# A change to a kernel

A Trainium2 kernel in Tile. Each change is traced through the code before it is run; then its result is given, and at the end why.

## The reference

~~~python
import numpy as np
def setup_inputs():
    B, S, D = (16, 2048, 1024)
    return {'x': np.random.randn(B, S, D).astype(np.float32), 'w': np.random.randn(D, D).astype(np.float32), 'decay': (0.9 * np.random.rand(D) + 0.05).astype(np.float32)}
def reference(x, w, decay):
    B, S, D = x.shape
    xw = x @ w
    out = np.zeros_like(xw)
    out[:, 0, :] = xw[:, 0, :].copy()
    for t in range(1, S):
        out[:, t, :] = decay[None, :] * out[:, t - 1, :] + xw[:, t, :]
    return out.astype(np.float32)
import numpy as _np_drawn
_drawn = setup_inputs
def setup_inputs():
    _np_drawn.random.seed(47498954)
    return _drawn()
~~~

## The kernel

This version passes the check below.

~~~python
import dataclasses
from contextlib import ExitStack
import concourse.bass as bass
import concourse.tile as tile
from concourse import mybir
from concourse._compat import with_exitstack
from concourse.masks import make_identity
FP32 = mybir.dt.float32
BF16 = mybir.dt.bfloat16
ALU = mybir.AluOpType
def _ap(ap_obj: bass.AP, new_ap, extra_offset=0):
    return dataclasses.replace(
        ap_obj,
        ap=[list(p) for p in new_ap],
        offset=ap_obj.offset + extra_offset,
    )
@with_exitstack
def kernel_body(
    ctx: ExitStack,
    tc: tile.TileContext,
    x: bass.AP,
    w: bass.AP,
    decay: bass.AP,
    out: bass.AP,
):
    nc = tc.nc
    pin = tc.keep_in_program_order
    B, S, D = x.shape
    assert w.shape == (D, D)
    NQ = 4
    P = 32
    CQ = D // NQ
    K = CQ // P
    M = K // 2
    TL = 512
    NJ = TL // P
    NC = S // TL
    R = K // 2
    CH = D // 2
    CR = CH // NQ
    const = ctx.enter_context(tc.tile_pool(name="const", bufs=1))
    sb = ctx.enter_context(tc.tile_pool(name="sb", bufs=1))
    psp = ctx.enter_context(tc.tile_pool(name="psp", bufs=1, space=bass.MemoryType.PSUM))
    turns = {}
    def ring(pool, name, count, shape, dtype=FP32):
        i = turns[name] = turns.get(name, -1) + 1
        return pool.tile(shape, dtype, name=f"{name}{i % count}")
    def quad(q):
        return slice(q * P, (q + 1) * P)
    chunks = [(b, c * TL) for b in range(B) for c in range(NC)]
    nch = len(chunks)
    groups = [[c, c + 1] for c in range(0, nch, 2)]
    for g in groups:
        assert chunks[g[0]][0] == chunks[g[1]][0]
    dec = const.tile([128, K], FP32, name="dec")
    squares = [const.tile([128, K], FP32, name="squares")]
    wsb = const.tile([128, K, K, NQ, P], BF16, name="wsb")
    wcols = wsb.rearrange("p k (h r) q i -> p k h q r i", h=2)
    def ot_tile(nj):
        return ring(sb, "ot", 4, [128, nj, CR])
    xb_of = {}
    xw_of = {}
    xt_of = {}
    def load(c, q, j0=0, j1=NJ):
        b, t0 = chunks[c]
        if c not in xb_of:
            xb_of[c] = ring(sb, "xb", 3, [128, NJ, CQ], BF16)
        pin(nc.gpsimd.dma_start(
            out=xb_of[c][quad(q), j0:j1],
            in_=_ap(x, [[D, P], [P * D, j1 - j0], [1, CQ]],
                    (b * S + t0 + j0 * P) * D + q * CQ)))
    def turn(c, j0=0, j1=NJ, m0=0, m1=M):
        if c not in xw_of:
            xw_of[c] = ring(sb, "xw", 2, [128, M, NJ, P, 2], BF16)
        src = xb_of[c][:, j0:j1].rearrange("p j c -> p (j c)").bitcast(FP32)
        dst = xw_of[c].rearrange("p m j i e -> p (m j i e)").bitcast(FP32)
        pin(nc.vector.transpose(
            out=dst.rearrange("p (m j i) -> p j m i", m=M, i=P)[:, j0:j1, m0:m1],
            in_=src.rearrange("p (j m c) -> p j m c", m=M, c=P)[:, :, m0:m1]))
    def part(c, copy, m0, m1, j0=0, j1=NJ):
        if c not in xt_of:
            xt_of[c] = ring(sb, "xt", 5, [128, M, 2, TL], BF16)
        src = xw_of[c][:, m0:m1, j0:j1].rearrange("p m j i e -> p m e (j i)")
        pin(copy(out=xt_of[c][:, m0:m1, :, j0 * P:j1 * P], in_=src))
    def matmul(ps, n, k, xt, t0=0, t1=TL, start=0, pairs=None):
        if pairs is None:
            rhs = xt[:, k // 2, k % 2, t0:t1]
        else:
            rhs = pairs[:, k // 2, t0 // P:t1 // P, :, k % 2].rearrange("p j i -> p (j i)")
        lhs = wsb[:, k, n].rearrange("p q i -> p (q i)")
        pin(nc.tensor.matmul(
            out=ps[:, t0:t1] if ps.shape[1] >= t1 else ps,
            lhsT=lhs,
            rhs=rhs,
            start=(k == 0 and t0 == start),
            stop=(k == K - 1),
        ))
    last = {}
    class Tile:
        def __init__(self, g, n, ps, outlets):
            self.b, self.t0 = chunks[g[0]]
            self.T = TL * len(g)
            self.n, self.ps, self.outlets = n, ps, outlets
            self.paired = n % R != R - 1
            if len(tiles) in flips or len(tiles) - len(slots) in flips:
                self.paired = not self.paired
            self.turn = len(tiles)
            self.lot = sum(t.paired for t in tiles)
            self.prev = None if self.t0 == 0 else last[n]
            if self.t0 + self.T < S:
                last[n] = const.tile([128, 1], FP32, name=f"keep{n}", bufs=2)
                self.keep = last[n]
            else:
                self.keep = None
        @property
        def so(self):
            if not hasattr(self, "held"):
                self.held = sb.tile([128, 2 * TL + 2], FP32, name=f"so{self.turn % 4}")
            return self.held
        def decayed(self, src):
            h = ring(sb, "h", 4, [128, TL])[:, 0:self.T // 2]
            pin(nc.scalar.activation(
                out=h, in_=src, func=mybir.ActivationFunctionType.Copy,
                scale=dec[:, self.n:self.n + 1]))
            return h
        def pair(self):
            if self.paired:
                self.copy()
                self.odd()
                self.zero()
                self.join()
        def copy(self):
            self.xs = sb.tile([128, 2 * TL], FP32, name=f"xs{self.lot % 3}")[:, 0:self.T]
            pin(nc.scalar.copy(out=self.xs, in_=self.ps))
        def odd(self):
            self.g = self.decayed(self.ps[:, 0:self.T:2])
        def zero(self):
            if self.prev is None:
                pin(nc.gpsimd.memset(self.so[:, 1:2], 0.0))
            else:
                pin(nc.scalar.copy(out=self.so[:, 1:2], in_=self.prev))
        def join(self):
            odds = self.xs[:, 1:self.T:2]
            pin(nc.gpsimd.tensor_tensor(out=odds, in0=self.g, in1=odds, op=ALU.add))
        def scan(self):
            T, n, so = self.T, self.n, self.so
            if self.paired:
                pin(nc.vector.tensor_tensor_scan(
                    out=so[:, 3:T + 2:2],
                    data0=squares[-1][:, n:n + 1].to_broadcast([128, T // 2]),
                    data1=self.xs[:, 1:T:2],
                    initial=0.0 if self.prev is None else self.prev,
                    op0=ALU.mult,
                    op1=ALU.add,
                ))
            else:
                parts = self.ps if isinstance(self.ps, tuple) else (self.ps,)
                size = T // len(parts)
                for i, ps in enumerate(parts):
                    self.run(ps, i * size, size)
        def run(self, ps, t, size):
            n, so = self.n, self.so
            if t:
                before = so[:, t + 1:t + 2]
            else:
                before = 0.0 if self.prev is None else self.prev
            pin(nc.vector.tensor_tensor_scan(
                out=so[:, t + 2:t + 2 + size],
                data0=dec[:, n:n + 1].to_broadcast([128, size]),
                data1=ps,
                initial=before,
                op0=ALU.mult,
                op1=ALU.add,
            ))
        def scan_half(self, half):
            size = self.T // 2
            self.run(self.ps[half], half * size, size)
        def complete(self):
            if self.paired:
                self.even()
                self.fill()
            if self.keep is not None:
                self.save()
        def even(self):
            self.h = self.decayed(self.so[:, 1:self.T + 1:2])
        def fill(self):
            T = self.T
            pin(nc.gpsimd.tensor_tensor(
                out=self.so[:, 2:T + 2:2], in0=self.h, in1=self.xs[:, 0:T:2], op=ALU.add))
        def save(self):
            pin(nc.scalar.copy(out=self.keep, in_=self.so[:, self.T + 1:self.T + 2]))
        def back(self, half=None):
            n, c0 = self.n, self.n % R * P
            for outlet in self.outlets:
                if half not in (None, outlet.half):
                    continue
                t0, nj = outlet.t0, outlet.nj
                pin(nc.vector.transpose(
                    out=outlet.ot[:, :, c0:c0 + P],
                    in_=self.so[:, 2 + t0:2 + t0 + nj * P].rearrange(
                        "p (i t) -> p i t", t=P)))
                outlet.missing.remove(n)
                if not outlet.missing:
                    outlet.store(self.b, self.t0)
    class Outlet:
        def __init__(self, ns, nj, half=0, queues=(nc.sync,), pieces=1):
            self.pieces = pieces
            self.ns, self.missing, self.half = ns, set(ns), half
            self.nj, self.t0, self.queues = nj, half * nj * P, queues
            self.ot = ot_tile(nj)
        def store(self, b, t0):
            n0 = self.ns[0]
            c0 = n0 % R * P
            size = len(self.ns) * P
            nj = self.nj // self.pieces
            for j in range(0, self.nj, nj):
                for i, q in enumerate((0, 2, 1, 3)):
                    pin(self.queues[i % len(self.queues)].dma_start(
                        out=_ap(out, [[D, P], [P * D, nj], [1, size]],
                                (b * S + t0 + self.t0 + j * P) * D
                                + n0 // R * CH + q * CR + c0),
                        in_=self.ot[quad(q), j:j + nj, c0:c0 + size]))
    room = [ot_tile(2 * NJ).rearrange("p j c -> p (j c)") for _ in range(2)]
    size = M * CH
    stage = {(0, 0): room[0][:, 0:size],
             (0, 1): room[0][:, size:size * 3 // 2].bitcast(BF16),
             (1, 0): room[1][:, 0:size // 2].bitcast(BF16),
             (1, 1): room[1][:, size // 2:size].bitcast(BF16)}
    def load_w(queues, h, e):
        for i, q in enumerate((0, 2, 1, 3)):
            pin(queues[i % len(queues)].dma_start(
                out=stage[h, e][quad(q)].rearrange("p (m d) -> p m d", m=M),
                in_=_ap(w, [[2 * D, P], [2 * P * D, M], [1, CH]],
                        (q * CQ + e) * D + h * CH)))
    def settle(h, e, m, copy):
        src = stage[h, e][:, m * CH:(m + 1) * CH]
        pin(copy(out=wcols[:, 2 * m + e, h],
                 in_=src.rearrange("p (q r i) -> p q r i", q=NQ, r=R)))
    idle = const.tile([128, TL], BF16, name="idle")
    spare = ring(psp, "spare", 1, [128, TL])
    rows = const.tile([128, 2, P], FP32, name="rows")
    touch = const.tile([128, 1], BF16, name="touch")
    load_w((nc.sync, nc.scalar), 0, 0)
    pin(nc.vector.memset(idle, 0.0))
    pin(nc.vector.memset(rows, 0.0))
    pin(nc.scalar.copy(out=touch, in_=idle[:, 0:1]))
    gates = [const.tile([128, 128], BF16, name=f"gate{q}") for q in range(NQ)]
    for gate in gates:
        pin(nc.vector.memset(gate, 0.0))
    def spin(count, by):
        for _ in range(count):
            pin(nc.tensor.matmul(out=spare, lhsT=by, rhs=idle, start=True, stop=True))
    spin(22, idle[:, 0:128])
    H = NJ // 2
    halves = ((0, H), (H, NJ))
    for q in range(NQ):
        pin(nc.sync.dma_start(
            out=rows[q * P:q * P + R],
            in_=_ap(decay, [[P, R], [CH, 2], [1, P]], q * CR)))
    cols = const.tile([128, 2, P], FP32, name="cols")
    def load_half(i):
        for q in range(NQ):
            load(i // 2, q, *halves[i % 2])
    def spin_on(q):
        pin(nc.scalar.copy(out=gates[q][quad(q), 0:1], in_=xb_of[0][quad(q), 0, 0:1]))
        spin(3 if q < NQ - 1 else 2, gates[q])
    def load_part(i):
        load_w((nc.gpsimd,), *((0, 1), (1, 0), (1, 1))[i])
    def part_one(i, copy):
        part(i // 8, copy, i % 4, i % 4 + 1, *halves[i // 4 % 2])
    def settle_one(i, copy):
        settle(i // 8, i // 4 % 2, i % 4, copy)
    def decays(i):
        pin(nc.vector.transpose(out=cols, in_=rows))
        pin(nc.vector.tensor_copy(
            out=dec.rearrange("p (h r) -> p h r", h=2), in_=cols[:, :, 0:R]))
        square(0)
    def square(i):
        pin(nc.vector.tensor_tensor(
            out=squares[-1][:, 0:K], in0=dec, in1=dec, op=ALU.mult))
    def square_again(i):
        squares.append(ring(psp, "spare1", 1, [128, TL]))
        pin(nc.scalar.copy(out=squares[1][:, 0:K], in_=squares[0]))
    ident = const.tile([128, 128], FP32, name="ident")
    def identity(i):
        pin(nc.gpsimd.memset(ident, 0.0))
        pin(nc.gpsimd.affine_select(
            out=ident, in_=ident, compare_op=ALU.not_equal, fill=1.0, base=0,
            pattern=[[-1, 128]], channel_multiplier=1))
    def ending(i):
        b, t0 = chunks[-1]
        nb = TL // 128
        pts = [ring(psp, name, count, [128, R, 128])
               for name, count in (("spare1", 1), ("ps", 3), ("ps", 3), ("spare", 1))]
        wides = [ring(sb, *spot, [128, NQ, R, P])
                 for spot in (("xb", 3), ("xb", 3), ("xb", 3), ("h", 4))]
        def cross(blocks, rs):
            for i in blocks:
                for r in rs:
                    t = 2 + i * 128
                    pin(nc.tensor.transpose(
                        out=pts[i][:, r], in_=tiles[r - R].so[:, t:t + 128], identity=ident))
        def leave(i, copy):
            pin(copy(out=wides[i].rearrange("p q r i -> p r q i"),
                     in_=pts[i].rearrange("p r (q i) -> p r q i", q=NQ)))
            pin(nc.sync.dma_start(
                out=_ap(out, [[D, 128], [1, CH]], (b * S + t0 + i * 128) * D + CH),
                in_=wides[i].rearrange("p q r i -> p (q r i)")))
        cross((0,), range(R))
        cross((1,), range(R))
        cross((2, 3), range(R - 1))
        cross((2, 3), (R - 1,))
        for i in range(nb):
            leave(i, (nc.scalar.copy, nc.vector.tensor_copy)[i % 2])
    slots = [(g, n) for g in groups[:-1] for n in range(K)]
    slots += [([c], n) for c in groups[-1] for n in range(K)]
    tiles = []
    def turn_and_load(c):
        turn(c)
        if 2 <= c < nch - 3:
            loads.extend((c + 3, q) for q in range(NQ))
    loads = [(c, q) for c in (2, 3, 4) for q in range(NQ)]
    deeds = {
        "P": lambda s: tiles[s % len(slots)].pair(),
        "S": lambda s: tiles[s % len(slots)].scan(),
        "C": lambda s: tiles[s % len(slots)].complete(),
        "B": lambda s: tiles[s % len(slots)].back(),
        "T": turn_and_load,
        "X": lambda c: part(c, nc.scalar.copy, 0, 2),
        "Y": lambda c: part(c, nc.scalar.copy, 2, M),
        "x": lambda c: part(c, nc.vector.tensor_copy, 0, 2),
        "y": lambda c: part(c, nc.vector.tensor_copy, 2, M),
        "W": lambda i: settle_one(i, nc.vector.tensor_copy),
        "w": lambda i: settle_one(i, nc.scalar.copy),
        "M": load_half,
        "U": load_part,
        "E": lambda i: turn(i // 8, *halves[i // 4 % 2], i % 4, i % 4 + 1),
        "F": lambda i: part_one(i, nc.vector.tensor_copy),
        "G": lambda i: part_one(i, nc.scalar.copy),
        "K": spin_on,
        "D": decays,
        "d": square_again,
        "I": identity,
        "V": ending,
        "p": lambda s: tiles[s % len(slots)].copy(),
        "g": lambda s: tiles[s % len(slots)].odd(),
        "z": lambda s: tiles[s % len(slots)].zero(),
        "j": lambda s: tiles[s % len(slots)].join(),
        "a": lambda s: tiles[s % len(slots)].scan_half(0),
        "b": lambda s: tiles[s % len(slots)].scan_half(1),
        "h": lambda s: tiles[s % len(slots)].even(),
        "c": lambda s: tiles[s % len(slots)].fill(),
        "k": lambda s: tiles[s % len(slots)].save(),
        "L": lambda i: load(*loads.pop(0)) if loads else None,
    }
    agenda = {
        -99: "M0 M1 U0 M2 M3 U1 U2 w0 W1 w2 W3 K0 K1 K2 K3 E0 E1 G0 E2 G1 E3 F2 G3 E4 E5 G4 E6 G5 E7 F6 G7 W4 w5 W6 W7 D E8 E9 G8 E10 G9 E11 F10 G11 E12 L E13 G12 L E14 G13 E15 L F14 G15",
        0: "p0 z0 W8 W9 W10 W11",
        1: "g0",
        2: "L S1 L",
        3: "p2 z2 L g2 j0 S3 w12 w13 L w14 L w15 k1",
        4: "j2 B1 d k3",
        5: "p4 L S0 L g4 S2 L k0 h0 j4 B3 h2",
        6: "k2 c0 T2 c2 p5 g5 B0 L X2 L",
        7: "B2 L L Y2 T3 L z4 z5 j5 p6 S4 z6 L g6 L X3 S5 j6 S7 Y3 L S6 h4 k7 k5 c4 k4 h5 B7",
        8: "",
        9: "k6 h6 c5 B4",
        10: "p8 g8 c6 T4 z8 p9 j8 g9 B5 X4",
        11: "L j9 B6 p10 S8 L z9 z10 g10 S9 h8",
        12: "j10 Y4 S11 L c8 h9 T5 c9",
        13: "p12 L g12 B9 j12 X5 S10 L",
        14: "Y5 B8 L B11 h10 z12 c10 S13",
        15: "p14 L g14 S12 j14 T6 h12 L",
        16: "p15 c12 g15 B10 L X6 j15 B12",
        17: "z14 Y6 S14 L B13 z15 h14 S15 p16 z16 c14",
        18: "g16 T7 L h15 j16 p17 g17 B14 z17 c15 X7",
        19: "S16 j17 p18 B15 L g18 L S17 k16 h16 z18 j18",
        20: "Y7 S19 L c16 k17 h17 T8 k19 L c17",
        21: "p20 g20 L S18 X8 j20 B17 B19",
        22: "L h18 p21 c18 B16 k18 g21 B18 Y8 z20 L j21 S20",
        23: "p22 z21 z22 S21 L h20 g22 T9 c20 h21",
        24: "k21 k20 j22 S23 X9 L c21 Y9 B20 L",
        25: "B23 k23 p24 B21 g24 z24 j24 S22 z25",
        26: "p25 T10 k22 h22 g25 c22 S24 X10 j25",
        27: "B22 p26 S25 g26 z26 Y10 j26",
        28: "S27 h25 h24 c25 S26 c24",
        29: "B27 h26 c26 T11 p28 g28 j28 B24",
        30: "p29 B25 g29 z28 j29 S28 z29 S29",
        31: "h28 p30 c28 B26 g30 h29 B28 j30 z30",
        32: "c29 S31 S30 h30 B29 c30 p32 g32 z32 j32 B30 B31 L L",
        33: "p33 g33 z33 j33 S32 h32 c32 k32 L L",
        -20: "z-20",
        -19: "p-20 g-20",
        -18: "j-20 S-19 S-20 k-19 B-19",
        -17: "h-20 k-20 c-20 S-18 k-18",
        -16: "I S-17 B-20 p-16 g-16 j-16",
        -15: "z-15 k-17 B-18 z-16",
        -14: "p-15 g-15 z-14 j-15 B-17",
        -13: "p-14 S-16 g-14 j-14 S-15 h-16 k-16 c-16",
        -12: "S-13 h-15 k-15 c-15 S-14 k-13",
        -11: "p-12 B-13 h-14 B-15 g-12 c-14 k-14 B-16",
        -10: "j-12 B-14 z-12 S-12 z-10 S-11",
        -9: "p-10 k-12 g-10 h-12 B-11 j-10 k-11",
        -8: "S-9 c-12 S-10 k-9",
        -7: "z-7 B-12 h-10 k-10 B-9 c-10 S-8",
        -6: "p-7 g-7 j-7 B-10 B-8",
        -5: "S-7 S-6 h-7 c-7",
        -4: "z-4 S-5 B-7",
        -3: "p-4 B-6 g-4 B-5 j-4",
        -2: "S-3 S-4",
        -1: "S-2 h-4 c-4 a-1 b-1 V",
    }
    flips = (1, 13, 15, -19, -18, -11, -8, -6, -3, -2)
    later = {}
    begun = {"T": 12, "X": 11, "Y": 11}
    for c in range(5, nch):
        first = c // 2 * K
        ahead = (7, 6, 4) if c % 2 else (11, 10, 8)
        for letter, a in zip("TXY", ahead):
            if c >= begun[letter]:
                later.setdefault(first - a, []).append(f"{letter}{c}")
    def usual(s):
        paired = [t.paired for t in tiles]
        do = [f"P{s}"] if paired[s] else []
        if paired[s - 1]:
            do.append(f"S{s - 1}")
        if not paired[s]:
            do.append(f"S{s}")
        do.append(f"C{s - 1}")
        if paired[s - 2]:
            do.append(f"B{s - 2}")
        if not paired[s - 1]:
            do.append(f"B{s - 1}")
        return do + later.get(s, []) + ["L"] * (2 if len(loads) > NQ else 1)
    def rest(s):
        do = [f"S{s - 1}"] if tiles[s - 1].paired else []
        do.append(f"C{s - 1}")
        if tiles[s - 2].paired:
            do.append(f"B{s - 2}")
        return do + [f"B{s - 1}"] + later.get(s, []) + ["L"] * len(loads)
    def perform(do):
        for deed in do:
            deeds[deed[0]](int(deed[1:] or 0))
    perform(agenda[-99].split())
    spares = [spare] + [ring(psp, "spare1", 1, [128, TL])]
    for step, (g, n) in enumerate(slots):
        T = TL * len(g)
        left = step - len(slots)
        if n % R == 0:
            ns, nj = range(n, n + R), T // P
            outlets = [Outlet(ns, nj)]
        if left == -R:
            outlets = []
        if step == 0:
            heads = [ring(psp, "ps", 3, [128, T]) for _ in range(3)]
            firsts = [ps[:, 0:TL] for ps in heads] + [spares[0]]
            seconds = [ps[:, TL:T] for ps in heads] + [spares[1]]
            for j0, j1 in halves:
                for k in range(0, K, 2):
                    for i in range(R):
                        matmul(firsts[i], i, k, xt_of[0], j0 * P, j1 * P, pairs=xw_of[0])
            for k in range(1, K, 2):
                for i in range(R):
                    matmul(firsts[i], i, k, xt_of[0])
            for k0 in range(0, K, 2):
                for i in range(R):
                    for k in (k0, k0 + 1):
                        matmul(seconds[i], i, k, xt_of[1], 0, H * P,
                               pairs=xw_of[1] if k0 < 4 else None)
            for i in range(R):
                for k in range(K):
                    matmul(seconds[i], i, k, xt_of[1], H * P, TL, H * P,
                           pairs=xw_of[1] if i < 2 else None)
        if step < R:
            ps = heads[n] if n < 3 else tuple(spares)
        else:
            if step == K + 1:
                ps = nexts
            elif len(g) == 2 or n % R < 3:
                ps = ring(psp, "ps", 3, [128, T])
            else:
                ps = ring(psp, "spare", 1, [128, TL])
            todo = [(k, l) for k in range(K) for l in range(len(g))]
            if step < K:
                todo.sort(key=lambda kl: kl[0] % 2)
            elif step == K:
                todo = []
                nexts = ring(psp, "ps", 3, [128, T])
                for l in range(len(g)):
                    for i, both in enumerate((ps, nexts)):
                        for k in range(K):
                            matmul(both[:, l * TL:(l + 1) * TL], n + i, k, xt_of.get(g[l]),
                                   pairs=xw_of[g[l]] if g[l] in (3,) else None)
            elif step == K + 1:
                todo = []
            if left == -1:
                ps = tuple(both[:, t:t + TL // 2] for t, both in zip(
                    (0, TL // 2), (ps, ring(psp, "ps", 3, [128, TL]))))
                for t, half in zip((0, TL // 2), ps):
                    for k in range(K):
                        matmul(half, n, k, xt_of[g[0]], t, t + TL // 2, t)
                todo = []
            for k, l in todo:
                matmul(ps[:, l * TL:(l + 1) * TL], n, k, xt_of[g[l]])
        tiles.append(Tile(g, n, ps, outlets))
        do = agenda.get(step, agenda.get(left) if left >= -20 else None)
        if do is None:
            do = usual(step)
        else:
            do = do.split()
            if left == -20:
                do = rest(step) + do
        perform(do)
    assert not loads
_INS = ['x', 'w', 'decay']
_OUTS = [((16, 2048, 1024), 'float32')]
def kernel(**inputs):
    import numpy as _np
    import concourse.bacc as _bacc
    import concourse.tile as _tile
    from concourse import mybir as _mybir
    from concourse.bass_utils import run_bass_kernel_spmd as _run
    nc = _bacc.Bacc("TRN2", target_bir_lowering=False, num_devices=1)
    arrays, args = {}, []
    for name in _INS:
        a = _np.ascontiguousarray(inputs[name])
        if a.dtype.kind in "iu":
            a = a.astype(_np.int64)
        arrays[f"in_{name}_dram"] = a
        args.append(nc.dram_tensor(f"in_{name}_dram", a.shape, _mybir.dt.from_np(a.dtype), kind="ExternalInput").ap())
    for i, (shape, dtype) in enumerate(_OUTS):
        dt = _mybir.dt.from_np(_np.dtype(dtype))
        args.append(nc.dram_tensor(f"out_{i}_dram", shape, dt, kind="ExternalOutput").ap())
    with _tile.TileContext(nc) as tc:
        kernel_body(tc, *args)
    r = _run(nc, [arrays], core_ids=[0])
    got = tuple(r.results[0][f"out_{i}_dram"] for i in range(len(_OUTS)))
    return got[0]
~~~

## The check

Each version is built for the chip and then run in the instruction-level simulator with its race detector on. The run must end, and the outputs must be finite and agree with the reference within bounds. A version can fail by a data race, a semaphore race, a deadlock, NaN or inf, wrong values, a read of memory that it has not written, or a refusal by the build. The simulator fills memory that was never written with NaN and refuses most reads of bytes that still belong to an earlier tile. Tile gives a tile its slot at its first write; tiles of one tag take their slots in the order in which the code first writes them, while other ready work may be reordered; a deadlock over slots is found when the kernel is built. The race detector takes semaphore waits and drains, with what follows from them, as order. Queue order serves between TensorE's matmuls and transposes, except in the row-tile case below; on another engine it does not order a compute instruction's write after an earlier compute instruction's read, whatever the distance. It also counts as data races, when nothing orders them, two engines on one PSUM bank and 32-partition quadrant, reads included; two matmuls from different row tiles of one tiling mode into one bank and quadrant; and two Pool instructions in which different Q7 cores both read or both write the same 16 partitions, the cores being counted from each operand's start partition. A wait on an engine's compute instruction covers its earlier compute instructions. Most reads of SBUF or PSUM bytes last written under another tensor's name are refused, padding included.

## Change 1, to the kernel above

~~~diff
--- before.py
+++ after.py
@@ -203,23 +203,22 @@
                 if not outlet.missing:
                     outlet.store(self.b, self.t0)
     class Outlet:
-        def __init__(self, ns, nj, half=0, queues=(nc.sync,), pieces=1):
-            self.pieces = pieces
+        def __init__(self, ns, nj, half=0, shared=False):
             self.ns, self.missing, self.half = ns, set(ns), half
-            self.nj, self.t0, self.queues = nj, half * nj * P, queues
+            self.nj, self.t0, self.shared = nj, half * nj * P, shared
             self.ot = ot_tile(nj)
         def store(self, b, t0):
+            self.b, self.at = b, t0 + self.t0
+            self.send(nc.sync, (0, 1) if self.shared else (0, 2, 1, 3))
+        def send(self, queue, quads):
             n0 = self.ns[0]
             c0 = n0 % R * P
             size = len(self.ns) * P
-            nj = self.nj // self.pieces
-            for j in range(0, self.nj, nj):
-                for i, q in enumerate((0, 2, 1, 3)):
-                    pin(self.queues[i % len(self.queues)].dma_start(
-                        out=_ap(out, [[D, P], [P * D, nj], [1, size]],
-                                (b * S + t0 + self.t0 + j * P) * D
-                                + n0 // R * CH + q * CR + c0),
-                        in_=self.ot[quad(q), j:j + nj, c0:c0 + size]))
+            for q in quads:
+                pin(queue.dma_start(
+                    out=_ap(out, [[D, P], [P * D, self.nj], [1, size]],
+                            (self.b * S + self.at) * D + n0 // R * CH + q * CR + c0),
+                    in_=self.ot[quad(q), :, c0:c0 + size]))
     room = [ot_tile(2 * NJ).rearrange("p j c -> p (j c)") for _ in range(2)]
     size = M * CH
     stage = {(0, 0): room[0][:, 0:size],
@@ -342,6 +341,7 @@
         "d": square_again,
         "I": identity,
         "V": ending,
+        "O": lambda s: tiles[s].outlets[0].send(nc.scalar, (2, 3)),
         "p": lambda s: tiles[s % len(slots)].copy(),
         "g": lambda s: tiles[s % len(slots)].odd(),
         "z": lambda s: tiles[s % len(slots)].zero(),
@@ -390,23 +390,23 @@
         32: "c29 S31 S30 h30 B29 c30 p32 g32 z32 j32 B30 B31 L L",
         33: "p33 g33 z33 j33 S32 h32 c32 k32 L L",
         -20: "z-20",
-        -19: "p-20 g-20",
+        -19: "p-20 g-20 O-21",
         -18: "j-20 S-19 S-20 k-19 B-19",
         -17: "h-20 k-20 c-20 S-18 k-18",
         -16: "I S-17 B-20 p-16 g-16 j-16",
         -15: "z-15 k-17 B-18 z-16",
         -14: "p-15 g-15 z-14 j-15 B-17",
-        -13: "p-14 S-16 g-14 j-14 S-15 h-16 k-16 c-16",
+        -13: "p-14 S-16 g-14 O-17 j-14 S-15 h-16 k-16 c-16",
         -12: "S-13 h-15 k-15 c-15 S-14 k-13",
         -11: "p-12 B-13 h-14 B-15 g-12 c-14 k-14 B-16",
         -10: "j-12 B-14 z-12 S-12 z-10 S-11",
-        -9: "p-10 k-12 g-10 h-12 B-11 j-10 k-11",
+        -9: "O-13 p-10 k-12 g-10 h-12 B-11 j-10 k-11",
         -8: "S-9 c-12 S-10 k-9",
         -7: "z-7 B-12 h-10 k-10 B-9 c-10 S-8",
-        -6: "p-7 g-7 j-7 B-10 B-8",
+        -6: "p-7 g-7 j-7 B-10 O-9 B-8",
         -5: "S-7 S-6 h-7 c-7",
         -4: "z-4 S-5 B-7",
-        -3: "p-4 B-6 g-4 B-5 j-4",
+        -3: "p-4 B-6 g-4 B-5 j-4 O-5",
         -2: "S-3 S-4",
         -1: "S-2 h-4 c-4 a-1 b-1 V",
     }
@@ -448,7 +448,7 @@
         left = step - len(slots)
         if n % R == 0:
             ns, nj = range(n, n + R), T // P
-            outlets = [Outlet(ns, nj)]
+            outlets = [Outlet(ns, nj, shared=left >= -6 * R)]
         if left == -R:
             outlets = []
         if step == 0:
~~~

### Trace

1. The hunks in order.
   - `Outlet.__init__`: `queues` and `pieces` go and `shared` comes. The `ot` tile is still taken by `ot_tile(nj)`, from tags `ot0` to `ot3`.
   - `store`: records `self.b` and `self.at`, then sends on `nc.sync` either four quads or, if shared, quads 0 and 1.
   - `send(queue, quads)`: one DMA per quad from `self.ot` to `out`.
   - `deeds`: new letter `O`, `tiles[s].outlets[0].send(nc.scalar, (2, 3))`.
   - `agenda`: `O-21`, `O-17`, `O-13`, `O-9`, `O-5` at left = -19, -13, -9, -6, -3.
   - Main loop: `shared=left >= -6 * R`.

2. Constants. `NQ=4`, `P=32`, `CQ=256`, `K=8`, `M=4`, `R=4`, `TL=512`, `NC=4`, `nch=64`, so there are 32 groups. `slots` has 31·8 + 2·8 = 264 entries. `left = step - 264`. Left -24 is step 240 (n=0 of group 30), left -20 is step 244, left -16 is step 248, left -8 is step 256.

3. Does `send` address the same bytes as the old `store`? With the defaults `pieces=1` and one queue, the old offset was `(b*S + t0 + self.t0)*D + n0//R*CH + q*CR + c0`, with `nj` blocks. The new one has `self.at = t0 + self.t0`, the same `[[D, P], [P*D, nj], [1, size]]` and the source `self.ot[quad(q), :, c0:c0+size]`. The offsets are equal. For `shared=False` the four sync DMAs are the same, in the order 0, 2, 1, 3. No caller passes `queues` or `pieces`: the only construction is in the main loop. This closes. A plain fp32 DMA issued from the scalar queue is legal; the Trainium skill's DMA page gives SP and ACT as HWDGE issuers.

4. Which outlets are shared? `left >= -24` at `n % R == 0` gives steps 240, 244, 248, 252, 256 and 260. At left -4 `outlets = []` follows, so the last one is unused, and its tile is never written. Five outlets therefore need quads 2 and 3 from an `O` deed, and there are five deeds: -21 for step 240's outlet, -17 for 244's, -13 for 248's, -9 for 252's and -5 for 256's. By intent the count matches.

5. Which tile does `tiles[s]` name? Every other deed writes `tiles[s % len(slots)]`, so -21 becomes 243 there. `O` writes `tiles[s]` with a negative `s`, and Python counts that from the end of the list as it stands. `tiles.append(...)` comes before `perform(do)`, so at step `264 + left` the list holds `265 + left` entries, not 264.
   - `O-21` at left -19: length 246, entry 225.
   - `O-17` at left -13: length 252, entry 235.
   - `O-13` at left -9: length 256, entry 243.
   - `O-9` at left -6: length 259, entry 250.
   - `O-5` at left -3: length 262, entry 257.
   
   Outlets are shared by four steps, so these are the outlets made at steps 224, 232, 240, 248 and 256. Only the last is the intended one. The lookup raises no Python error, since those tiles have a nonempty `outlets`, and `self.b` and `self.at` were set by their finished `store` calls.

6. What does `O-21` then read? It reads `ot` of the outlet made at step 224. `ot_tile` uses `ring(sb, "ot", 4, ...)`. The two `room` tiles take counts 0 and 1, and the outlet of step 4m takes count m + 2. Step 224 is m = 56, count 58, name `ot2`. Step 240 is m = 60, count 62, name `ot2` as well. Pool `sb` has `bufs=1`, so both tiles share one slot, and the tile of step 240 can have the slot only once the tile of step 224 is released after all its accessors.

7. Is step 240's tile first written before that read in the code? Tile 240 has n = 0 and is paired; left -24 is not in `flips`. Steps 240 to 243 use `usual`, as left is below -20. `usual(242)` begins `P242 S241 C241 B240`, since tiles 240 to 242 are paired. `B240` is the pinned `nc.vector.transpose` that first writes the new `ot2`. `O-21` comes at step 245, so the late read of the old `ot2` is written three steps after the first write of the new one.

8. Could the late DMA be moved ahead of `B240`? It is wrapped in `pin`, on the scalar engine, and stands after `p-20 g-20` and after all earlier scalar work. Step 243 does `P242`'s follow-up: tile 243 has n = 3 and is unpaired, so `usual(243)` begins `S242 S243 C242`. `S242` is a pinned vector scan, after `B240` on vector. `C242` calls `even`, a pinned scalar activation reading `so[:, 1:T+1:2]`, which `S242` writes. The chain is then:
   - `B240` waits for the slot `ot2`.
   - The slot waits for the scalar DMAs of `O-21`.
   - Those stand after the `even` of tile 242 on scalar.
   - That `even` needs `S242`.
   - `S242` stands after `B240` on vector.
   
   The chain closes on itself. No reordering of other ready work breaks it, because each link is a pin, a data dependency or the one-slot tag.

9. Could the old tile instead be given up at the second `pool.tile` call, which would make the late read one of reused bytes? A slot passes at the first write, and a release depends on all accessors of the tile, the late DMA included. So the new tile waits rather than overwriting, and the read never reaches reused bytes. The cycle is over slots, and such a cycle is found at the build.

10. The remaining places. `O-17` reads step 232's outlet: m = 58, count 60, `ot0`. The next `ot0` is count 64, m = 62, step 248, first written by one of the `B-16` to `B-13` deeds. `B-13` is at left -11 and `B-16` closes at -11, while `O-17` is at left -13, so this read comes before the reuse and closes without a cycle. `O-13` reads step 240's outlet, `ot2`, at left -9; the next `ot2` is step 256's, first written by `B-8` or a sibling: `B-7` is at -4 and `B-8` at -6, so this one closes too. `O-9` reads step 248's outlet, whose last `B-16` was at left -11, and `O-5` reads step 256's after `B-5`. Those are ordered by data.

11. Values, were the build to get through. Quads 2 and 3 of the outlets of steps 244 and 252 are sent by no deed, so those parts of `out` would never be written. This is a second fault, met only at the end of a run, after the one in step 8.

12. Weighing. The slot cycle on `ot2` holds on every schedule and is met while the kernel is built; the missing stores would need a run. The forecast is a deadlock at the build, caused by `tiles[s]` counting from the end of a list that is still growing.

Verdict before the run: it deadlocks (chance of passing: 2 in 100).

### Result

The version deadlocked.

~~~text
DeadlockException: Deadlock detected!
Tile ot2_7826 (needed by I-7921, InstStreamTranspose from kernel.py::198) is waiting for a slot of tag 'ot2' (without tag= or offset=, a tile's tag is its name) of pool 'sb' (bufs=1); all of that tag's slots are held by ot2_7330.
Tile ps2_8001 (needed by I-8002, InstMatmult from kernel.py::91) is waiting for a slot of tag 'ps2' (without tag= or offset=, a tile's tag is its name) of pool 'psp' (bufs=1); all of that tag's slots are held by ps2_7924.
If the tiles on a line above must be live at the same time, raise bufs= for their tag or give some of them another tag.
  line 534, in kernel: with _tile.TileContext(nc) as tc:
~~~

## Trying a fix

Steps 5 to 8 found it: `ot2_7826` is step 240's tile, `I-7921` is `B240`, and `ot2_7330` is step 224's tile, kept by `O-21`. The `ps2_8001` line, held by `ps2_7924`, is likely downstream of that stall. The wrong index also causes step 11's missing stores.

~~~diff
--- before.py
+++ after.py
@@ -342,5 +342,5 @@
         "I": identity,
         "V": ending,
-        "O": lambda s: tiles[s].outlets[0].send(nc.scalar, (2, 3)),
+        "O": lambda s: tiles[s % len(slots)].outlets[0].send(nc.scalar, (2, 3)),
         "p": lambda s: tiles[s % len(slots)].copy(),
         "g": lambda s: tiles[s % len(slots)].odd(),
~~~

The five deeds now name entries 243, 247, 251, 255 and 259, hence the outlets of steps 240, 244, 248, 252 and 256. Each stands after its outlet's four `B` deeds. The next `ot2` write comes at left -6, after `O-21` at -19, so no slot cycle remains and every quad is sent once. Scalar DMAs waiting on vector work are a small remaining risk, since their place in the pinned order is new. Chance of passing: 91 in 100.

The patched version passed the check.

The run confirms that the modulo index removes the slot deadlock and that the outputs, quads 2 and 3 included, agree with the reference; on a chip the patched version was not run. The patch cures the fault: each `O` reaches its own finished outlet. It adds no ordering and gives up nothing of the change, since the scalar queue still sends half of each of the five shared outlets that are stored. No other printed line needs mending.

## Why change 1 failed

The deciding rule concerns slots: a tile takes its slot at its first write, and a slot is free only after every accessor of the old tile. A use written after the next tile's first write can therefore close a cycle. Before the change, `store` issued all four DMAs as soon as the last `back` had finished an outlet, so no use of `ot` came after the next tile's first write.

On a chip. The build stops while the instructions are being ordered, so no program exists and nothing reaches a chip.

The trace in hindsight. The forecast was right, by the real cause; steps 5 to 8 decided it, and their arithmetic and chain recount correctly.

Step 5 is false in "Every other deed writes `tiles[s % len(slots)]`": deeds such as `T`, `M` and `K` do not index `tiles`, and `V` calls `ending`, which reads `tiles[r - R]`. The other lambdas that index `tiles` do use the modulo. Step 10 is false in "whose last `B-16` was at left -11": the last of that outlet is `B-14`, at left -10, still before `O-9` at left -6.

The result bears out step 9: the new tile waits and the cycle is found at the build. Step 11's unsent quads were not run in the failing version; the patched version sends them.

To carry over. When a deferred action looks up earlier work by a negative index, evaluate the list's length at the moment of the call. Then check whether a later tile that needs the slot of the tile it really reaches is first written before that action in the program.
